# Start-up of the first feed-forward phase: order of the input loads, and the landing and hi/lo split of the first weight unit

A Trainium2 kernel in raw Bass, reviewed for correctness before it was run.

## The reference

~~~python
import jax, jax.numpy as jnp
from jax import lax
import numpy as np
import math
D_MODEL = 1024
BATCH = 1
SEQ = 256
DEPTH = 1
HEAD_DIM = 64
N_HEADS_MOBA = 8
N_HEADS_SB = 8
D_MOBA = N_HEADS_MOBA * HEAD_DIM
D_SB = N_HEADS_SB * HEAD_DIM
MOBA_BLOCK = 256
MOBA_TOP_K = 3
Q_CHUNK = 128
ROPE_THETA = 500000.0
ROPE_DIM = HEAD_DIM // 4
D_FF = 2816
FFN_RES = 0.5
EPS = 1e-6
D_IN = 3 * D_MOBA + 3 * D_SB + 2 * D_MODEL
NEG = -1e30
def rms_norm(x, g):
    x32 = x.astype(jnp.float32)
    y = x32 * lax.rsqrt(jnp.mean(x32 * x32, axis=-1, keepdims=True) + EPS)
    return y.astype(x.dtype) * g
def swiglu(x, w_gate, w_up, w_down):
    return (jax.nn.silu(x @ w_gate) * (x @ w_up)) @ w_down
def partial_rotary(x, positions):
    half = ROPE_DIM // 2
    inv_freq = ROPE_THETA ** (-jnp.arange(half, dtype=jnp.float32) * 2.0 / ROPE_DIM)
    ang = positions.astype(jnp.float32)[:, None, :, None] * inv_freq
    cos = jnp.cos(ang).astype(x.dtype)
    sin = jnp.sin(ang).astype(x.dtype)
    x1, x2, rest = x[..., :half], x[..., half:ROPE_DIM], x[..., ROPE_DIM:]
    return jnp.concatenate([x1 * cos - x2 * sin, x2 * cos + x1 * sin, rest], axis=-1)
def split_heads(x, n):
    b, t, _ = x.shape
    return x.reshape(b, t, n, HEAD_DIM).transpose(0, 2, 1, 3)
def merge_heads(x):
    b, h, t, d = x.shape
    return x.transpose(0, 2, 1, 3).reshape(b, t, h * d)
def moba_attention(q, k, v):
    B, H, T, hd = q.shape
    nb = -(-T // MOBA_BLOCK)
    pad = nb * MOBA_BLOCK - T
    k_pad = jnp.pad(k, ((0, 0), (0, 0), (0, pad), (0, 0)))
    v_pad = jnp.pad(v, ((0, 0), (0, 0), (0, pad), (0, 0)))
    kb = k_pad.reshape(B, H, nb, MOBA_BLOCK, hd)
    vb = v_pad.reshape(B, H, nb, MOBA_BLOCK, hd)
    k_mean = jnp.mean(kb.astype(jnp.float32), axis=3)
    k_sel = min(MOBA_TOP_K, nb)
    scale = hd ** -0.5
    bi = jnp.arange(B)[:, None, None, None]
    hi = jnp.arange(H)[None, :, None, None]
    offs = jnp.arange(MOBA_BLOCK)
    blk_ids = jnp.arange(nb)
    def chunk(c):
        start = c * Q_CHUNK
        qc = lax.dynamic_slice_in_dim(q, start, Q_CHUNK, axis=2)
        t = start + jnp.arange(Q_CHUNK)
        own = start // MOBA_BLOCK
        gate = jnp.einsum('bhqd,bhnd->bhqn', qc.astype(jnp.float32), k_mean)
        gate = jnp.where(blk_ids < own, gate, NEG)
        _, idx = lax.top_k(gate, k_sel)
        valid = idx < own
        ks = kb[bi, hi, idx]
        vs = vb[bi, hi, idx]
        s_sel = jnp.einsum('bhqd,bhqkld->bhqkl', qc, ks).astype(jnp.float32) * scale
        s_sel = jnp.where(valid[..., None], s_sel, NEG).reshape(B, H, Q_CHUNK, k_sel * MOBA_BLOCK)
        k_own = lax.dynamic_index_in_dim(kb, own, axis=2, keepdims=False)
        v_own = lax.dynamic_index_in_dim(vb, own, axis=2, keepdims=False)
        s_own = jnp.einsum('bhqd,bhld->bhql', qc, k_own).astype(jnp.float32) * scale
        pos_own = own * MOBA_BLOCK + offs
        s_own = jnp.where(pos_own[None, :] <= t[:, None], s_own, NEG)
        p = jax.nn.softmax(jnp.concatenate([s_sel, s_own], axis=-1), axis=-1).astype(v.dtype)
        p_sel = p[..., :k_sel * MOBA_BLOCK].reshape(B, H, Q_CHUNK, k_sel, MOBA_BLOCK)
        p_own = p[..., k_sel * MOBA_BLOCK:]
        return (jnp.einsum('bhqkl,bhqkld->bhqd', p_sel, vs)
                + jnp.einsum('bhql,bhld->bhqd', p_own, v_own))
    out = lax.map(chunk, jnp.arange(T // Q_CHUNK))
    return out.transpose(1, 2, 0, 3, 4).reshape(B, H, T, hd)
def stick_breaking_attention(q, k, v):
    B, H, T, hd = q.shape
    scale = hd ** -0.5
    s_pos = jnp.arange(T)
    def chunk(c):
        start = c * Q_CHUNK
        qc = lax.dynamic_slice_in_dim(q, start, Q_CHUNK, axis=2)
        t = start + jnp.arange(Q_CHUNK)
        z = jnp.einsum('bhqd,bhsd->bhqs', qc, k).astype(jnp.float32) * scale
        past = s_pos[None, :] < t[:, None]
        log_fail = jnp.where(past, jax.nn.log_sigmoid(-z), 0.0)
        later = lax.cumsum(log_fail, axis=3, reverse=True) - log_fail
        w = jnp.where(past, jnp.exp(jax.nn.log_sigmoid(z) + later), 0.0)
        return jnp.einsum('bhqs,bhsd->bhqd', w.astype(v.dtype), v)
    out = lax.map(chunk, jnp.arange(T // Q_CHUNK))
    return out.transpose(1, 2, 0, 3, 4).reshape(B, H, T, hd)
def hybrid_mixer(u, positions, w_in, b_gate, w_branch_moba, w_branch_sb, w_out):
    proj = u @ w_in
    cuts = [D_MOBA, 2 * D_MOBA, 3 * D_MOBA, 3 * D_MOBA + D_SB, 3 * D_MOBA + 2 * D_SB,
            3 * D_MOBA + 3 * D_SB, 3 * D_MOBA + 3 * D_SB + D_MODEL]
    q_a, k_a, v_a, q_b, k_b, v_b, g_a, g_b = jnp.split(proj, cuts, axis=-1)
    q_a = partial_rotary(split_heads(q_a, N_HEADS_MOBA), positions)
    k_a = partial_rotary(split_heads(k_a, N_HEADS_MOBA), positions)
    y_a = merge_heads(moba_attention(q_a, k_a, split_heads(v_a, N_HEADS_MOBA)))
    y_b = merge_heads(stick_breaking_attention(split_heads(q_b, N_HEADS_SB),
                                               split_heads(k_b, N_HEADS_SB),
                                               split_heads(v_b, N_HEADS_SB)))
    gates = jax.nn.sigmoid(jnp.concatenate([g_a, g_b], axis=-1) + b_gate)
    gate_a, gate_b = gates[..., :D_MODEL], gates[..., D_MODEL:]
    merged = gate_a * (y_a @ w_branch_moba) + gate_b * (y_b @ w_branch_sb)
    return merged @ w_out
def first_inputs(seed: int = 0) -> dict:
    key = jax.random.key(seed)
    ks = jax.random.split(key, 18)
    def w(k, shape, fan_in):
        return jax.random.normal(k, shape, jnp.float32) * fan_in ** -0.5
    def gain(k):
        return 1.0 + 0.05 * jax.random.normal(k, (DEPTH, D_MODEL), jnp.float32)
    return {
        "x": jax.random.normal(ks[0], (BATCH, SEQ, D_MODEL), jnp.float32),
        "positions": jnp.broadcast_to(jnp.arange(SEQ, dtype=jnp.int32), (BATCH, SEQ)),
        "ffn1_norm": gain(ks[1]),
        "ffn1_w_gate": w(ks[2], (DEPTH, D_MODEL, D_FF), D_MODEL),
        "ffn1_w_up": w(ks[3], (DEPTH, D_MODEL, D_FF), D_MODEL),
        "ffn1_w_down": w(ks[4], (DEPTH, D_FF, D_MODEL), D_FF),
        "mix_norm": gain(ks[5]),
        "w_in": w(ks[6], (DEPTH, D_MODEL, D_IN), D_MODEL),
        "b_gate": 0.02 * jax.random.normal(ks[7], (DEPTH, 2 * D_MODEL), jnp.float32),
        "w_branch_moba": w(ks[8], (DEPTH, D_MOBA, D_MODEL), D_MOBA),
        "w_branch_sb": w(ks[9], (DEPTH, D_SB, D_MODEL), D_SB),
        "w_out": w(ks[10], (DEPTH, D_MODEL, D_MODEL), D_MODEL),
        "ffn2_norm": gain(ks[11]),
        "ffn2_w_gate": w(ks[12], (DEPTH, D_MODEL, D_FF), D_MODEL),
        "ffn2_w_up": w(ks[13], (DEPTH, D_MODEL, D_FF), D_MODEL),
        "ffn2_w_down": w(ks[14], (DEPTH, D_FF, D_MODEL), D_FF),
        "final_norm": 1.0 + 0.05 * jax.random.normal(ks[15], (D_MODEL,), jnp.float32),
    }
def first_block(x, positions, ffn1_norm, ffn1_w_gate, ffn1_w_up, ffn1_w_down, mix_norm, w_in,
              b_gate, w_branch_moba, w_branch_sb, w_out, ffn2_norm, ffn2_w_gate, ffn2_w_up,
              ffn2_w_down, final_norm):
    h = x
    for l in range(DEPTH):
        h = h + FFN_RES * swiglu(rms_norm(h, ffn1_norm[l]), ffn1_w_gate[l], ffn1_w_up[l], ffn1_w_down[l])
        h = h + hybrid_mixer(rms_norm(h, mix_norm[l]), positions, w_in[l], b_gate[l],
                             w_branch_moba[l], w_branch_sb[l], w_out[l])
        h = h + FFN_RES * swiglu(rms_norm(h, ffn2_norm[l]), ffn2_w_gate[l], ffn2_w_up[l], ffn2_w_down[l])
    return rms_norm(h, final_norm)
N_HEADS_FOX = 8
N_HEADS_DSA = 8
N_IDX_HEADS = 8
IDX_DIM = 64
TOPK_MAX = 256
Q_BLOCK = 128
N_BUCKETS = 32
MAX_DISTANCE = 128
NEG_INF = -1e30
FOX_W = N_HEADS_FOX * HEAD_DIM
DSA_W = N_HEADS_DSA * HEAD_DIM
IDX_Q_W = N_IDX_HEADS * IDX_DIM
IN_SPLITS = (FOX_W, FOX_W, FOX_W, N_HEADS_FOX,
             DSA_W, HEAD_DIM, HEAD_DIM,
             IDX_Q_W, IDX_DIM, N_IDX_HEADS,
             D_MODEL, D_MODEL)
IN_WIDTH = 3 * FOX_W + N_HEADS_FOX + DSA_W + 2 * HEAD_DIM + IDX_Q_W + IDX_DIM + N_IDX_HEADS + 2 * D_MODEL
def rms_norm_2(x, g):
    xf = x.astype(jnp.float32)
    y = xf * lax.rsqrt(jnp.mean(xf * xf, axis=-1, keepdims=True) + EPS)
    return (y * g.astype(jnp.float32)).astype(x.dtype)
def swiglu_ffn(x, g, w_gate, w_up, w_down):
    h = rms_norm_2(x, g)
    return (jax.nn.silu(h @ w_gate) * (h @ w_up)) @ w_down
def t5_causal_bucket(rel):
    max_exact = N_BUCKETS // 2
    relf = jnp.maximum(rel, 1).astype(jnp.float32)
    large = max_exact + (jnp.log(relf / max_exact) / math.log(MAX_DISTANCE / max_exact)
                         * (N_BUCKETS - max_exact)).astype(jnp.int32)
    large = jnp.minimum(large, N_BUCKETS - 1)
    return jnp.where(rel < max_exact, rel, large)
def split_columns(z):
    outs, off = [], 0
    for w in IN_SPLITS:
        outs.append(z[..., off:off + w])
        off += w
    return outs
def fox_attention(q, k, v, log_f):
    S = q.shape[1]
    cum = jnp.cumsum(log_f, axis=1).transpose(0, 2, 1)
    scale = HEAD_DIM ** -0.5
    outs = []
    for start in range(0, S, Q_BLOCK):
        end = start + Q_BLOCK
        logits = jnp.einsum('bqhd,bkhd->bhqk', q[:, start:end], k[:, :end]).astype(jnp.float32) * scale
        logits = logits + cum[:, :, start:end, None] - cum[:, :, None, :end]
        qpos = jnp.arange(start, end)[:, None]
        kpos = jnp.arange(end)[None, :]
        logits = jnp.where(kpos <= qpos, logits, NEG_INF)
        p = jax.nn.softmax(logits, axis=-1).astype(v.dtype)
        outs.append(jnp.einsum('bhqk,bkhd->bqhd', p, v[:, :end]))
    return jnp.concatenate(outs, axis=1)
def dsa_attention(q, k, v, q_idx, k_idx, w_idx, rel_bias):
    S = q.shape[1]
    topk = min(TOPK_MAX, S // 4)
    scale = HEAD_DIM ** -0.5
    idx_scale = IDX_DIM ** -0.5
    w = w_idx.astype(jnp.float32) * (N_IDX_HEADS ** -0.5)
    gather = jax.vmap(lambda arr, ind: arr[ind])
    outs = []
    for start in range(0, S, Q_BLOCK):
        end = start + Q_BLOCK
        n_keys = min(S, max(end, topk))
        qpos = jnp.arange(start, end)
        kpos = jnp.arange(n_keys)
        causal = kpos[None, :] <= qpos[:, None]
        s_idx = jax.nn.relu(jnp.einsum('bqhd,bkd->bqhk', q_idx[:, start:end],
                                       k_idx[:, :n_keys]).astype(jnp.float32) * idx_scale)
        score = jnp.einsum('bqhk,bqh->bqk', s_idx, w[:, start:end])
        score = jnp.where(causal[None], score, NEG_INF)
        _, sel = lax.top_k(score, topk)
        valid = sel <= qpos[None, :, None]
        k_sel = gather(k, sel)
        v_sel = gather(v, sel)
        logits = jnp.einsum('bqhd,bqkd->bhqk', q[:, start:end], k_sel).astype(jnp.float32) * scale
        bucket = t5_causal_bucket(jnp.maximum(qpos[None, :, None] - sel, 0))
        bias = rel_bias.astype(jnp.float32)[bucket]
        logits = logits + bias.transpose(0, 3, 1, 2)
        logits = jnp.where(valid[:, None], logits, NEG_INF)
        p = jax.nn.softmax(logits, axis=-1).astype(v.dtype)
        outs.append(jnp.einsum('bhqk,bqkd->bqhd', p, v_sel))
    return jnp.concatenate(outs, axis=1)
def second_inputs(seed: int = 0) -> dict:
    key = jax.random.key(seed)
    ks = jax.random.split(key, 24)
    f32 = jnp.float32
    def dense(k, fan_in, fan_out):
        return jax.random.normal(k, (fan_in, fan_out), f32) * fan_in ** -0.5
    def gain(k, n):
        return 1.0 + 0.02 * jax.random.normal(k, (n,), f32)
    return {
        "x": jax.random.normal(ks[0], (BATCH, SEQ, D_MODEL), f32),
        "ffn1_norm": gain(ks[1], D_MODEL),
        "ffn1_w_gate": dense(ks[2], D_MODEL, D_FF),
        "ffn1_w_up": dense(ks[3], D_MODEL, D_FF),
        "ffn1_w_down": dense(ks[4], D_FF, D_MODEL),
        "mix_norm": gain(ks[5], D_MODEL),
        "w_in": dense(ks[6], D_MODEL, IN_WIDTH),
        "b_forget": 1.0 + 0.1 * jax.random.normal(ks[7], (N_HEADS_FOX,), f32),
        "fox_q_norm": gain(ks[8], HEAD_DIM),
        "fox_k_norm": gain(ks[9], HEAD_DIM),
        "dsa_q_norm": gain(ks[10], HEAD_DIM),
        "dsa_k_norm": gain(ks[11], HEAD_DIM),
        "rel_bias": 0.5 * jax.random.normal(ks[12], (N_BUCKETS, N_HEADS_DSA), f32),
        "w_branch_a": dense(ks[13], FOX_W, D_MODEL),
        "w_branch_b": dense(ks[14], DSA_W, D_MODEL),
        "w_out": dense(ks[15], D_MODEL, D_MODEL),
        "ffn2_norm": gain(ks[16], D_MODEL),
        "ffn2_w_gate": dense(ks[17], D_MODEL, D_FF),
        "ffn2_w_up": dense(ks[18], D_MODEL, D_FF),
        "ffn2_w_down": dense(ks[19], D_FF, D_MODEL),
    }
def second_block(x, ffn1_norm, ffn1_w_gate, ffn1_w_up, ffn1_w_down, mix_norm, w_in, b_forget,
              fox_q_norm, fox_k_norm, dsa_q_norm, dsa_k_norm, rel_bias,
              w_branch_a, w_branch_b, w_out, ffn2_norm, ffn2_w_gate, ffn2_w_up, ffn2_w_down):
    B, S, _ = x.shape
    for _layer in range(DEPTH):
        x = x + 0.5 * swiglu_ffn(x, ffn1_norm, ffn1_w_gate, ffn1_w_up, ffn1_w_down)
        h = rms_norm_2(x, mix_norm)
        (fq, fk, fv, ff, dq, dk, dv, iq, ik, iw, ga, gb) = split_columns(h @ w_in)
        fq = rms_norm_2(fq.reshape(B, S, N_HEADS_FOX, HEAD_DIM), fox_q_norm)
        fk = rms_norm_2(fk.reshape(B, S, N_HEADS_FOX, HEAD_DIM), fox_k_norm)
        fv = fv.reshape(B, S, N_HEADS_FOX, HEAD_DIM)
        log_f = jax.nn.log_sigmoid((ff + b_forget).astype(jnp.float32))
        o_a = fox_attention(fq, fk, fv, log_f).reshape(B, S, FOX_W)
        dq = rms_norm_2(dq.reshape(B, S, N_HEADS_DSA, HEAD_DIM), dsa_q_norm)
        dk = rms_norm_2(dk, dsa_k_norm)
        iq = iq.reshape(B, S, N_IDX_HEADS, IDX_DIM)
        o_b = dsa_attention(dq, dk, dv, iq, ik, iw, rel_bias).reshape(B, S, DSA_W)
        merged = jax.nn.sigmoid(ga) * (o_a @ w_branch_a) + jax.nn.sigmoid(gb) * (o_b @ w_branch_b)
        x = x + merged @ w_out
        x = x + 0.5 * swiglu_ffn(x, ffn2_norm, ffn2_w_gate, ffn2_w_up, ffn2_w_down)
    return x
def setup_inputs(seed=0):
    out = dict(first_inputs(seed))
    for name, value in second_inputs(seed + 1).items():
        if name != "x":
            out[name + "_2"] = value
    return out
def reference(
    x, positions, ffn1_norm, ffn1_w_gate, ffn1_w_up, ffn1_w_down, mix_norm, w_in, b_gate,
    w_branch_moba, w_branch_sb, w_out, ffn2_norm, ffn2_w_gate, ffn2_w_up, ffn2_w_down,
    final_norm, ffn1_norm_2, ffn1_w_gate_2, ffn1_w_up_2, ffn1_w_down_2, mix_norm_2, w_in_2,
    b_forget_2, fox_q_norm_2, fox_k_norm_2, dsa_q_norm_2, dsa_k_norm_2, rel_bias_2,
    w_branch_a_2, w_branch_b_2, w_out_2, ffn2_norm_2, ffn2_w_gate_2, ffn2_w_up_2, ffn2_w_down_2,
):
    x = first_block(
        x, positions, ffn1_norm, ffn1_w_gate, ffn1_w_up, ffn1_w_down, mix_norm, w_in, b_gate,
        w_branch_moba, w_branch_sb, w_out, ffn2_norm, ffn2_w_gate, ffn2_w_up, ffn2_w_down,
        final_norm,
    )
    return second_block(
        x, ffn1_norm_2, ffn1_w_gate_2, ffn1_w_up_2, ffn1_w_down_2, mix_norm_2, w_in_2,
        b_forget_2, fox_q_norm_2, fox_k_norm_2, dsa_q_norm_2, dsa_k_norm_2, rel_bias_2,
        w_branch_a_2, w_branch_b_2, w_out_2, ffn2_norm_2, ffn2_w_gate_2, ffn2_w_up_2,
        ffn2_w_down_2,
    )
_drawn_inputs = setup_inputs
def setup_inputs(seed=0):
    import zlib
    import numpy as np
    out = dict(_drawn_inputs(seed))
    spreads = {}
    factors = {'b_gate': 8.0,
     'ffn1_norm_2': 4.404,
     'mix_norm_2': 3.404,
     'b_forget_2': 41.151,
     'fox_q_norm_2': 8.0,
     'fox_k_norm_2': 8.0,
     'dsa_q_norm_2': 8.0,
     'dsa_k_norm_2': 8.0,
     'ffn2_norm_2': 7.235,
     'rel_bias_2': 3.108}
    for name, (base, spread) in spreads.items():
        noise = np.random.default_rng([zlib.crc32(name.encode()), seed]).standard_normal(out[name].shape)
        drawn = base * np.exp(spread * noise) if base else spread * noise
        out[name] = __import__('jax').numpy.asarray(drawn.astype(out[name].dtype))
    for name, factor in factors.items():
        out[name] = (out[name] * factor).astype(out[name].dtype)
    return out
~~~

## The kernel before

This version passed the check below.

Parts that the change does not touch are left out, as marked.

~~~python
from contextlib import ExitStack
import concourse.bass as bass
from concourse import mybir
F32 = mybir.dt.float32
F32R = mybir.dt.float32r
I32 = mybir.dt.int32
ALU = mybir.AluOpType
ACT = mybir.ActivationFunctionType
AX_X = mybir.AxisListType.X
P = 128
SEQ = 256
DM = 1024
FF = 2816
HD = 64
NH = 8
HW = NH * HD
KC = DM // P
TT = SEQ // P
NB = 512
CH = 256
NCH = FF // CH
EPS = 1e-6
NEG = -1e30
TOPK = min(256, SEQ // 4)
SC = 384
SLOTS = 4
UNIT = 2048
DMAS = 2
FFN_UNITS = 2 * NCH + NCH
PROJ = 10
MIX_UNITS = 2 * PROJ + 4 + 4
BASE = {}
_n = 0
for _ph, _k in (("F0", FFN_UNITS), ("M0", MIX_UNITS), ("F1", FFN_UNITS),
                ("F2", FFN_UNITS), ("M1", MIX_UNITS), ("F3", FFN_UNITS)):
    BASE[_ph] = _n
    _n += _k
UNITS = _n
TILES = {"F0": 0, "M0": 14, "F1": 30, "F2": 44, "M1": 58, "F3": 74}
FFN_OF = {"F0": 0, "F1": 1, "F2": 2, "F3": 3}
PREP_OF = {"F0": 0, "M0": 1, "F1": 2, "F2": 3, "M1": 4, "F3": 5}
NARROW = BASE["M1"] + 2
NW = 208
def steps_of(phase):
    b = BASE[phase]
    if phase[0] == "F":
        s = [[b + 2 * c, b + 2 * c + 1] for c in range(NCH)]
        d = b + 2 * NCH
        return s + [[u for u in (d + i, d + i + 1) if u < d + NCH] for i in range(0, NCH, 2)]
    return [[b + 2 * j, b + 2 * j + 1] for j in range(MIX_UNITS // 2)]
PHASES = ("F0", "M0", "F1", "F2", "M1", "F3")
STEPS = [(ph, i, us) for ph in PHASES for i, us in enumerate(steps_of(ph))]
def next_units(phase, i):
    n = next(k for k, s in enumerate(STEPS) if s[:2] == (phase, i)) + 1
    return STEPS[n][2] if n < len(STEPS) else []
def landed(u):
    n = sum(DMAS + (v in (NARROW, NARROW + 1)) for v in range(u % SLOTS, u + 1, SLOTS))
    return 16 * n
TY_AT = (38, 43)
def items_of(b):
    if b == 0:
        out = [(11, "TR", ("qa", 0)), (11, "TR", ("qa", 1)), (12, "TR", ("ka", 0)), (12, "TR", ("ka", 1))]
        out += [(t, "SM", ("moba", h)) for h, t in enumerate((14, 15, 17, 18, 19, 21, 22, 23))]
        out += [(20, "TR", ("qb", 0)), (20, "TR", ("qb", 1)), (24, "TR", ("kb", 0)), (24, "TR", ("kb", 1))]
        out += [(t, "SB", ("sb", h)) for h, t in enumerate((25, 27, 28, 30, 31, 33, 34, 36))]
        out += [(TY_AT[0], "TY", (0, 0)), (TY_AT[0] + 1, "TY", (0, 1)), (TY_AT[1], "TY", (1, 0)), (TY_AT[1], "TY", (1, 1))]
    else:
        out = [(6, "TR", ("iq", 0)), (7, "TR", ("iq", 1)), (11, "TR", ("kk", 0)), (11, "TR", ("kk", 1)),
               (13, "CU", ())]
        out += [(12 + h, "IX", h) for h in range(NH)]
        out += [(15, "TR", ("fq", 0)), (15, "TR", ("fq", 1)), (19, "TR", ("fk", 0)), (19, "TR", ("fk", 1))]
        out += [(t, "SM", ("fox", h)) for h, t in enumerate((21, 22, 23, 25, 26, 27, 28, 29))]
        out += [(29, "TR", ("dq", 0)), (30, "TR", ("dq", 1))]
        out += [(t, "SM", ("dsa", h)) for h, t in enumerate(range(32, 40))]
        out += [(TY_AT[0], "TY", (0, 0)), (TY_AT[0] + 1, "TY", (0, 1)), (TY_AT[1], "TY", (1, 0)), (TY_AT[1], "TY", (1, 1))]
    return sorted(out, key=lambda x: x[0])
# ... lines 77 to 104 left out
ITEMS, FLAT = plan()
HEADS = [it for it in FLAT if it.kind in ("SM", "SB")]
SM_AT = dict(soft=1, turn=2, out=3, norm=4)
SB_AT = dict(clamp=1, keep=2, sum=3, weigh=4, out=5, norm=6)
LAST_SLOT = 48
INV_FREQ = [500000.0 ** (-k * 2.0 / 16) for k in range(8)]
C_ID, C_CAUSAL, C_PAST, C_ONE, C_LE, C_GE, C_ALL = 0, 128, 512, 896, 1024, 1152, 1280
def build(nc, a, out):
    ctx = ExitStack()
    with ctx:
        def sb(name, shape, dt=F32):
            return ctx.enter_context(nc.sbuf_tensor(name, shape, dt))
        def sem(name):
            return ctx.enter_context(nc.semaphore(name))
        bank = [ctx.enter_context(nc.psum_tensor(f"bank{i}", [P, NB], F32)) for i in range(8)]
# ... lines 120 to 131 left out
        with hid:
            hT_hi = hid.enter_context(nc.sbuf_tensor("hT_hi", [P, FF // P, SEQ], F32R))
            hT_lo = hid.enter_context(nc.sbuf_tensor("hT_lo", [P, FF // P, SEQ], F32R))
        mix = ctx.enter_context(ExitStack())
        def mb(name, shape, dt=F32):
            return mix.enter_context(nc.sbuf_tensor(name, shape, dt))
# ... lines 138 to 140 left out
        with turned_a:
            yT_a_hi, yT_a_lo = (turned_a.enter_context(nc.sbuf_tensor(n, [P, HW // P, SEQ], F32R))
# ... lines 143 to 149 left out
        with split_soft:
            soft_hi, soft_lo = ([split_soft.enter_context(nc.sbuf_tensor(f"{n}{i}", [P, SC], F32R)) for i in range(2)]
# ... lines 152 to 155 left out
        with late:
            kT_b = late.enter_context(nc.sbuf_tensor("kT_b", [P, HW // P, SEQ], F32))
            v_b = late.enter_context(nc.sbuf_tensor("v_b", [P, TT, HW], F32))
            tri_r = late.enter_context(nc.sbuf_tensor("tri_r", [P, 2 * P], F32R))
            b_row = [late.enter_context(nc.sbuf_tensor(f"b_row{i}", [P, NB], F32)) for i in range(2)]
# ... lines 161 to 188 left out
        cosr = cols(16)
        sinr = cols(16)
        posf = cols(2)
        bfor = cols(8)
        guess = [sb("guess", [P, 16], I32), pool_cols[:, 4, :].bitcast(I32)]
        posi = gate[:, 1, 2 * SC:2 * SC + 2].bitcast(I32)
        ki = gate[:, 1, 2 * SC + 2:2 * SC + 18].bitcast(I32)
        hs = [[gate[:, 1, DM + (2 * i + t) * CH:DM + (2 * i + t + 1) * CH] for t in range(TT)] for i in range(2)]
        gsil = [gate[:, 0, DM + t * CH:DM + (t + 1) * CH] for t in range(TT)]
        onehot = gate[0:32, 1, 0:SC]
        gain_zf = gate[:, 1, 0:DM]
        tri_ge = gate[:, 1, DM:DM + P]
        lag_rows = gate[0:NH, 1, SC:2 * SC]
        raw_in = [sem(f"raw_in{i}") for i in range(SLOTS)]
        hi_done = sem("hi_done")
        lo_done = sem("lo_done")
        unit_used = sem("unit_used")
        tile_done = sem("tile_done")
        x_in = [sem("x_in0"), sem("x_in1")]
        ident_in = sem("ident_in")
        const_in = sem("const_in")
        gain_in = sem("gain_in")
        gained = sem("gained")
        x_turned = sem("x_turned")
        xT_hi_done = sem("xT_hi_done")
        xT_lo_done = sem("xT_lo_done")
        squared = sem("squared")
        rstd_done = sem("rstd_done")
        silu_done = sem("silu_done")
        h_done = sem("h_done")
        h_turned = sem("h_turned")
        hT_hi_done = sem("hT_hi_done")
        hT_lo_done = sem("hT_lo_done")
        evac_act = sem("evac_act")
        evac_dve = sem("evac_dve")
        rows_ready = sem("rows_ready")
        dq_ready = sem("dq_ready")
# ... lines 226 to 273 left out
        bias_rows = nc.dram_tensor("bias_rows", [NH, P, SC], F32).ap()
# ... lines 275 to 279 left out
        proj_at = [[512 * j for j in range(PROJ)],
                   [2184, None, 0, 512, 1024, 1544, 2768, 3280, 3792, 4304]]
        gains = ["ffn1_norm", "mix_norm", "ffn2_norm", "final_norm",
                 "ffn1_norm_2", "mix_norm_2", "ffn2_norm_2"]
        GAIN_OF = {"F0": 0, "M0": 1, "F1": 2, "Z": 3, "F2": 4, "M1": 5, "F3": 6}
        Q_FFN = [(0, 0), (0, 1), (1, 0), (1, 1)]
        Q_MIX = [(0, 0), (1, 0), (0, 1), (1, 1)]
        PREV = dict(zip(PHASES[1:], PHASES))
        NEXT = dict(zip(PHASES, PHASES[1:]))
        EARLY = {"M0": 1, "F1": 2, "F2": 1, "M1": 1, "F3": 2}
        def quarters(ph):
            return Q_MIX if ph in ("F0", "F1", "F3") else Q_FFN
        def turn_banks(ph):
            return [4, 5, 6, 7] if ph in ("F0", "F1", "F3") else [0, 1, 6, 7]
        def acc_bank(ph, tt, n):
            return bank[2 + 2 * tt + n] if ph[0] == "F" else bank[2 * n + tt]
        def wait_quarter(eng, ph, q):
            if ph[0] == "F":
                if q < 3:
                    eng.wait_ge(tile_done, TILES[ph] + NCH + q + 1)
                else:
                    eng.wait_ge(unit_used, BASE[ph] + FFN_UNITS)
            elif q % 2 == 0:
                eng.wait_ge(tile_done, TILES[ph] + PROJ + 4 + q // 2 + 1)
            else:
                eng.wait_ge(unit_used, BASE[ph] + MIX_UNITS - 2 + 2 * (q // 2))
        def wait_chunk(eng, ph, j, tt):
            if tt == 0:
                eng.wait_ge(tile_done, TILES[ph] + j + 1)
            else:
                eng.wait_ge(unit_used, BASE[ph] + 2 * j + 2)
        def head_bank(it):
            return bank[6 + it.m % 2]
        def rsqrt(eng, link, who, dst, src, n, mean):
            v, y, t = (z[:, 0:n] for z in newton[who])
            y0 = guess[who][:, 0:n]
            link(eng.tensor_scalar(v, src, mean, EPS, ALU.mult, ALU.add))
            link(eng.tensor_scalar(y0, v.bitcast(I32), -0.5, float(0x5F3759DF), ALU.mult, ALU.add))
            link(eng.tensor_scalar(v, v, -0.5, None, ALU.mult))
            y0 = y0.bitcast(F32)
            for k in range(3):
                y1 = dst if k == 2 else y
                link(eng.tensor_tensor(t, y0, y0, ALU.mult))
                link(eng.tensor_tensor(t, t, v, ALU.mult))
                if who == 0:
                    ins = eng.scalar_tensor_tensor(y1, t, 1.5, y0, ALU.add, ALU.mult)
                else:
                    link(eng.tensor_scalar(t, t, 1.5, None, ALU.add))
                    ins = eng.tensor_tensor(y1, t, y0, ALU.mult)
                if k < 2:
                    link(ins)
                y0 = y1
            return ins
        def head_norm(eng, link, who, src, dst, n):
            sums = (hss, hss_p)[who]
            tmp = gate[:, :, 3 * NB:3 * NB + n * HD]
            link(eng.tensor_tensor(tmp, src, src, ALU.mult))
            v = sums[:, 0:TT * n].rearrange("p (t h) -> p t h", t=TT)
            if who == 0:
# ... lines 339 to 346 left out
            link(rsqrt(eng, link, who, sums[:, 0:TT * n], sums[:, 0:TT * n], TT * n, 1.0 / HD))
            for tt in range(TT):
                ins = eng.tensor_tensor(dst[:, tt, :].rearrange("p (h d) -> p h d", d=HD),
                                        src[:, tt, :].rearrange("p (h d) -> p h d", d=HD),
                                        sums[:, tt * n:(tt + 1) * n].rearrange("p (h o) -> p h o", o=1)
                                        .to_broadcast([P, n, HD]), ALU.mult)
            return ins
        block = ctx.enter_context(nc.Block())
        MIX_IN = 16 * 10
        @block.sync
        def _(sp):
            def load_x(n):
                c = slice(n * NB, (n + 1) * NB)
                for tt in range(TT):
                    sp.dma_start(x[:, tt, c], a["x"][0, tt * P:(tt + 1) * P, c]).then_inc(x_in[n], 16)
            def free(u, i=0, k=0):
                if u >= SLOTS:
                    sp.wait_ge(lo_done, u + k * i - SLOTS + 1)
            def put(u, dst, src):
                sp.dma_start(dst, src).then_inc(raw_in[u % SLOTS], 16)
            def load_gate_up(f, c, hf, u, i=0, k=0):
                free(u, i, k)
                slot = raw[u % SLOTS][:].rearrange("p (k n) -> p k n", k=4)
                for s in range(2):
                    w = a[ffn_w[f][s]].rearrange("(k p) (c n) -> p k c n", p=P, n=CH)
                    put(u, slot[:, :, s * CH:(s + 1) * CH], w[:, 4 * hf:4 * hf + 4, c, :])
            def load_rows(w, u, r0, rows, c0, width):
                free(u)
                slot = raw[u % SLOTS][:, 0:rows * width].rearrange("p (k n) -> p k n", k=rows)
                w = w.rearrange("(k p) n -> p k n", p=P)
                h = rows // 2
                for s in range(2):
                    put(u, slot[:, s * h:(s + 1) * h, :], w[:, r0 + s * h:r0 + (s + 1) * h, c0:c0 + width])
            def load_narrow(u, hf):
                free(u)
                slot = raw[u % SLOTS][:, 0:4 * NW].rearrange("p (k n) -> p k n", k=4)
                w = a["w_in_2"].rearrange("(k p) n -> p k n", p=P)[:, 4 * hf:4 * hf + 4, :]
                put(u, slot[:, :, 0:8], w[:, :, 1536:1544])
                put(u, slot[:, :, 8:136], w[:, :, 2056:2184])
                put(u, slot[:, :, 136:208], w[:, :, 2696:2768])
            for ph in PHASES:
                u0 = BASE[ph]
                if ph[0] == "F":
                    f = FFN_OF[ph]
                    for c in range(1):
                        for hf in range(2):
                            load_gate_up(f, c, hf, u0 + 2 * c + hf)
                            if ph == "F0":
                                load_x(hf)
                    if ph == "F0":
                        load_gate_up(f, 1, 0, u0 + 2)
                        load_gate_up(f, 1, 1, u0 + 3)
                        load_gate_up(f, 2, 0, u0 + 4)
                        load_gate_up(f, 2, 1, u0 + 5)
                        first = 3
                    else:
                        first = 1
                    n = (NCH - first) // 2
                    with sp.Fori(0, n) as i:
                        for j in range(4):
                            load_gate_up(f, first + j // 2 + 2 * i, j % 2, u0 + 2 * first + j, i, 4)
                    for d in range(NCH):
                        load_rows(a[ffn_w[f][2]], u0 + 2 * NCH + d, 2 * d, 2, 0, DM)
                    continue
                b = int(ph[1])
                w_in = a[("w_in", "w_in_2")[b]]
                for j in range(PROJ):
                    for hf in range(2):
                        if proj_at[b][j] is None:
                            load_narrow(u0 + 2 * j + hf, hf)
                        else:
# ... lines 418 to 424 left out
            for q, (tt, n) in enumerate(Q_FFN):
                sp.wait_ge(gained, 4 * 7 + q + 1)
                sp.dma_start(out[0, tt * P:(tt + 1) * P, n * NB:(n + 1) * NB],
                             x[:, tt, n * NB:(n + 1) * NB]).then_inc(stored, 16)
            sp.wait_ge(stored, 16 * 4)
        @block.gpsimd
        def _(pool):
# ... lines 432 to 443 left out
            pool.dma_start(lgt[0:32, 0:NH], a["rel_bias_2"]).then_inc(table_in, 16)
            pool.wait_ge(hi_done, 4)
            pool.dma_start(const[:, P:], a["consts"][:, P:C_GE]).then_inc(const_in, 16)
            for m in range(1, 7):
# ... lines 448 to 451 left out
                if m == 1:
                    pool.wait_ge(vrow_sb, 1)
                    pool.dma_start(bias_rows, lag_rows.rearrange("h (o c) -> h o c", o=1).to_broadcast([NH, P, SC]))\
                        .then_inc(vrow_out, 16)
                    pool.wait_ge(unit_used, BASE["F0"] + FFN_UNITS)
                    pool.dma_start(tri_ge, a["consts"][:, C_GE:]).then_inc(tri_in, 16)
                    for g in range(4):
# ... lines 459 to 487 left out
        def _(act):
            chain = [0]
            def link(ins):
                chain[0] += 1
                ins.then_inc(act_chain, 1)
                act.wait_ge(act_chain, chain[0])
            def split_hi(u, i=0, k=0):
                n = 4 * NW if u in (NARROW, NARROW + 1) else UNIT
                act.wait_ge(raw_in[u % SLOTS], landed(u) + 16 * DMAS * (k // SLOTS) * i)
                if u >= SLOTS:
                    act.wait_ge(unit_used, u + k * i - SLOTS + 1)
                act.activation(w_hi[u % SLOTS][:, 0:n], raw[u % SLOTS][:, 0:n], ACT.Copy).then_inc(hi_done, 1)
            def turned_hi(ph, qs):
                for q in qs:
                    tt, n = quarters(ph)[q]
                    act.wait_ge(x_turned, 4 * PREP_OF[ph] + q + 1)
                    act.activation(xT_hi[:, 4 * n:4 * n + 4, tt * P:(tt + 1) * P],
                                   bank[turn_banks(ph)[q]][:].rearrange("p (k t) -> p k t", k=4),
                                   ACT.Copy).then_inc(xT_hi_done, 1)
            def square(g, after):
                for tt in range(TT):
# ... lines 509 to 520 left out
                else:
                    square(g, (4 * g + 2, 4 * g + 4))
            def silu(ph, c, i=0):
                for tt in range(TT):
                    if tt == 0:
                        act.wait_ge(tile_done, TILES[ph] + c + 2 * i + 1)
                    else:
                        act.wait_ge(unit_used, BASE[ph] + 2 * c + 2 + 4 * i)
                    g = GAIN_OF[ph]
                    act.activation(gsil[tt], bank[2 * (c % 2) + tt][:, 0:CH], ACT.Silu,
                                   scale=rstd[:, 2 * g + tt:2 * g + tt + 1]).then_inc(silu_done, 1)
            def hidden_hi(ph, c, i=0):
                act.wait_ge(h_turned, NCH * FFN_OF[ph] + c + 2 * i + 1)
                act.activation(hT_hi[:, bass.ds(2 * c + 4 * i, 2), :],
                               bank[6 + c % 2][:].rearrange("p (k t) -> p k t", k=2), ACT.Copy).then_inc(hT_hi_done, 1)
            def ffn(ph):
                u0 = BASE[ph]
                if ph == "F0":
                    split_hi(u0)
                    turned_hi(ph, (0, 1))
                    split_hi(u0 + 1)
                    turned_hi(ph, (2, 3))
                else:
                    turned_hi(ph, range(4))
                split_hi(u0 + 2)
                squares(ph)
                split_hi(u0 + 3)
                act.wait_ge(rstd_done, GAIN_OF[ph] + 1)
                with act.Fori(0, (NCH - 1) // 2) as i:
                    for j in range(2):
                        silu(ph, j, i)
                        split_hi(u0 + 4 + 2 * j, i, 4)
                        hidden_hi(ph, j, i)
                        split_hi(u0 + 5 + 2 * j, i, 4)
                for s in range(NCH, NCH + 6):
                    us = next_units(ph, s)
                    if s == NCH:
                        silu(ph, NCH - 1)
                    for u in us[:1]:
                        split_hi(u)
                    if s == NCH:
                        hidden_hi(ph, NCH - 1)
                    for u in us[1:]:
                        split_hi(u)
                    if ph == "F0" and s == NCH + 1:
                        act.wait_ge(vrow_mm, 1)
                        act.activation(lag_rows, bank[1][0:NH, 0:SC], ACT.Copy).then_inc(vrow_sb, 1)
                    if ph == "F0" and s == NCH + 2:
                        act.wait_ge(ang_done, 1)
                        act.activation(sinr, sinr, ACT.Sin).then_inc(sin_done, 1)
                        act.activation(cosr, cosr, ACT.Sin).then_inc(sin_done, 1)
            def mixer(b):
# ... lines 573 to 579 left out
                def evac(j):
                    def mv(dst, src, last=False):
                        ins = act.activation(dst, src, ACT.Copy, scale=r(tt))
                        if last:
                            ins.then_inc(evac_act, 1)
                    if j == 0:
                        act.wait_ge(rstd_done, g + 1)
                    for tt in range(TT):
                        src = bank[2 * (j % 2) + tt]
                        wait_chunk(act, ph, j, tt)
                        if b == 0:
                            if j in (2, 5):
                                mv((v_a, v_b)[j // 3][:, tt, :], src[:], True)
                            else:
                                c0 = HW * (j % 3)
                                mv(xg[:, tt, c0:c0 + HW], src[:], True)
                        elif j == 1:
                            mv(lgf[:, 8 * tt:8 * tt + 8], src[:, 0:8])
                            mv(xg[:, tt, 512:576], src[:, 8:72])
                            mv(dv[:, tt, :], src[:, 72:136])
                            mv(xg[:, tt, 640:704], src[:, 136:200])
                            mv(xg[:, tt, 704:768], src[:, 136:200])
                            mv(ifw[:, 8 * tt:8 * tt + 8], src[:, 200:208], True)
# ... lines 603 to 612 left out
                def turn(it):
# ... lines 614 to 617 left out
                    S = bank[4 + it.i % 2]
                    t = slice(tt * P, (tt + 1) * P)
                    full = S[:].rearrange("p (k t) -> p k t", k=4)
                    if name == "cu":
                        act.activation(ncum_hi[:], S[0:NH, 0:SEQ], ACT.Copy, scale=-1.0).then_inc(cum_hi, 1)
                        return
                    elif name == "kk":
# ... lines 625 to 644 left out
                def copy_turned(it):
                    act.wait_ge(turned, it.m + 1)
                    if it.m >= 2:
                        act.wait_ge(head_out, it.m - 1)
                    act.activation(probT[it.m % 2][:], head_bank(it)[:, 0:SC], ACT.Copy).then_inc(copied, 1)
                def sb_softplus(it):
                    act.wait_ge(clamped, it.sbs + 1)
# ... lines 652 to 664 left out
                def y_turned(it):
# ... lines 666 to 669 left out
                    act.activation(yT_hi[br][:, :, tt * P:(tt + 1) * P],
                                   bank[4 + it.i % 2][:].rearrange("p (k t) -> p k t", k=4),
                                   ACT.Copy).then_inc(y_hi, 1)
                for slot in range(LAST_SLOT):
                    j, q = divmod(slot, 4)
# ... lines 675 to 688 left out
                    if b == 0 and slot == 13:
                        act.wait_ge(tri_in, 16)
                        act.activation(tri_r[:, P:2 * P], ones, ACT.Copy)
                        act.activation(tri_r[:, 0:P], tri_ge, ACT.Copy).then_inc(tri_done, 1)
                    for it in ITEMS[b]:
                        if slot - it.slot == 1 and it.kind in ("TR", "CU"):
# ... lines 695 to 717 left out
                for q, (tt, n) in enumerate(Q_MIX):
                    act.wait_ge(m_turned, 4 * b + q + 1)
                    act.activation(xT_hi[:, 4 * n:4 * n + 4, tt * P:(tt + 1) * P],
                                   bank[4 + q][:].rearrange("p (k t) -> p k t", k=4), ACT.Copy).then_inc(mT_hi, 1)
                    if tt == 1:
                        split_hi(late_units[n])
                for u in next_units(ph, 13):
                    split_hi(u)
            act.preload_act_table_set("silu_and_others")
            act.dma_start(gain[0][:, 0:NB], a[gains[0]][0:NB].partition_broadcast(P)).then_inc(x_in[0], 16)
            act.dma_start(ident, a["consts"][:, 0:P]).then_inc(ident_in, 16)
            act.dma_start(gain[0][:, NB:], a[gains[0]][NB:].partition_broadcast(P)).then_inc(x_in[1], 16)
            ffn("F0")
            mixer(0)
            ffn("F1")
# ... lines 733 to 736 left out
        def _(dve):
            chain = [0]
            def link(ins):
                chain[0] += 1
                ins.then_inc(dve_chain, 1)
                dve.wait_ge(dve_chain, chain[0])
            def split_lo(u, i=0, k=0):
                n = 4 * NW if u in (NARROW, NARROW + 1) else UNIT
                dve.wait_ge(hi_done, u + k * i + 1)
                s = u % SLOTS
                dve.tensor_tensor(w_lo[s][:, 0:n], raw[s][:, 0:n], w_hi[s][:, 0:n], ALU.subtract).then_inc(lo_done, 1)
            def residual(ph, q):
                prev = PREV.get(ph)
# ... lines 750 to 755 left out
                                                  1.0 if prev[0] == "M" else 0.5, x[:, tt, c], ALU.mult, ALU.add))
                w = gain_zf if ph == "F2" else gain[g % 2][:]
                dve.tensor_tensor(xg[:, tt, c], x[:, tt, c], w[:, c], ALU.mult).then_inc(gained, 1)
            def turned_lo(ph, q):
                tt, n = quarters(ph)[q]
                dve.wait_ge(xT_hi_done, 4 * PREP_OF[ph] + q + 1)
                t = slice(tt * P, (tt + 1) * P)
                dve.tensor_tensor(xT_lo[:, 4 * n:4 * n + 4, t],
                                  bank[turn_banks(ph)[q]][:].rearrange("p (k t) -> p k t", k=4),
                                  xT_hi[:, 4 * n:4 * n + 4, t], ALU.subtract).then_inc(xT_lo_done, 1)
            def seam(ph):
                g = GAIN_OF[ph]
                if g:
                    dve.wait_ge(gain_in, 16 * g)
                if ph == "F2":
                    link(dve.tensor_tensor(gain_zf, gain[1][:], gain[0][:], ALU.mult))
                if ph == "F0":
                    for h in range(2):
                        split_lo(h)
                        turned_lo(ph, 2 * h)
                        turned_lo(ph, 2 * h + 1)
                    return
                order = ("r0", "r1", "r2", "l0", "l1", "r3", "l2", "l3") if quarters(ph) == Q_MIX else \
                        ("r0", "r1", "l0", "r2", "l1", "r3", "l2", "l3")
                for what in order:
                    (residual if what[0] == "r" else turned_lo)(ph, int(what[1]))
            def rms(g):
                dve.wait_ge(squared, 2 * (g + 1))
                rsqrt(dve, link, 0, rstd[:, 2 * g:2 * g + 2], ss[:, 2 * g:2 * g + 2], 2, 1.0 / DM).then_inc(rstd_done, 1)
                dve.wait_ge(rstd_done, g + 1)
            def two_norms():
                r3, r4 = rstd[:, 6:8], rstd[:, 8:10]
                for tt in range(TT):
                    dve.wait_ge(squared, 6 + tt + 1)
                    dve.tensor_tensor(x[:, tt, :], x[:, tt, :], gain[1][:], ALU.mult).then_inc(gained, 2)
                dve.wait_ge(squared, 8)
                link(dve.tensor_scalar(mean_sq, ss[:, 6:8], 1.0 / DM, EPS, ALU.mult, ALU.add))
# ... lines 793 to 799 left out
            def scale_x():
                for tt in range(TT):
                    ins = dve.tensor_scalar(x[:, tt, :], x[:, tt, :], rstd[:, 6 + tt:7 + tt], None, ALU.mult)
                link(ins)
            def hidden(ph, c, i=0):
                g = GAIN_OF[ph]
                for tt in range(TT):
                    dve.wait_ge(silu_done, 2 * NCH * FFN_OF[ph] + 2 * c + tt + 1 + 4 * i)
                    dve.scalar_tensor_tensor(hs[c % 2][tt], bank[2 * (c % 2) + tt][:, CH:2 * CH],
                                             rstd[:, 2 * g + tt:2 * g + tt + 1], gsil[tt],
                                             ALU.mult, ALU.mult).then_inc(h_done, 1)
            def hidden_lo(ph, c, i=0):
                dve.wait_ge(hT_hi_done, NCH * FFN_OF[ph] + c + 2 * i + 1)
                k = bass.ds(2 * c + 4 * i, 2)
                dve.tensor_tensor(hT_lo[:, k, :], bank[6 + c % 2][:].rearrange("p (k t) -> p k t", k=2),
                                  hT_hi[:, k, :], ALU.subtract).then_inc(hT_lo_done, 1)
            def ffn(ph):
                u0 = BASE[ph]
                seam(ph)
                split_lo(u0 + 2)
                if ph == "F2":
                    two_norms()
                else:
                    rms(GAIN_OF[ph])
                split_lo(u0 + 3)
                with dve.Fori(0, (NCH - 1) // 2) as i:
                    for j in range(2):
                        hidden(ph, j, i)
                        split_lo(u0 + 4 + 2 * j, i, 4)
                        hidden_lo(ph, j, i)
                        split_lo(u0 + 5 + 2 * j, i, 4)
                for s in range(NCH, NCH + 6):
                    us = next_units(ph, s)
# ... lines 833 to 858 left out
            def mixer(b):
# ... lines 860 to 898 left out
                def log_f():
                    dve.wait_ge(lnf, 1)
                    dve.scalar_tensor_tensor(lgf, lgf, 0.0, lgt, ALU.min, ALU.subtract).then_inc(rows_ready, 1)
                def gate_rows(j):
                    for tt in range(TT):
# ... lines 904 to 909 left out
                def soften(it):
# ... lines 911 to 922 left out
                    link(dve.tensor_reduce(rowmax[:, k + 1:k + 2], s[:, P:SC], AX_X, ALU.max))
                    dve.tensor_scalar(rowmax[:, k:k + 2], rowmax[:, k:k + 2], -1.0, None, ALU.mult).then_inc(maxed, 1)
                def finish_head(it):
                    br = 0 if it.what[0] in ("moba", "fox") else 1
                    h = it.what[1]
                    O = head_bank(it)[:, SC:NB]
# ... lines 929 to 940 left out
                def sb_clamp(it):
# ... lines 942 to 948 left out
                    dve.wait_ge(read_d, it.read)
                    dve.tensor_scalar(soft[it.m % 2][:], s[:], 30.0, None, ALU.min).then_inc(clamped, 1)
                def sb_keep(it):
                    dve.wait_ge(softplus, it.sbs + 1)
# ... lines 953 to 956 left out
                    link(dve.tensor_copy(hi[:], t[:]))
                    dve.tensor_tensor(lo[:], t[:], hi[:], ALU.subtract).then_inc(kept, 1)
                def sb_weigh(it):
                    dve.wait_ge(turned, it.m + 1)
# ... lines 961 to 999 left out
                def cum_lo(it):
                    dve.wait_ge(cum_hi, 1)
                    dve.scalar_tensor_tensor(ncum_lo[:], bank[4 + it.i % 2][0:NH, 0:SEQ], -1.0, ncum_hi[:],
                                             ALU.mult, ALU.subtract).then_inc(read_d, 1)
                def y_turned(it):
                    br, tt = it.what
                    dve.wait_ge(y_hi, 4 * b + 2 * br + tt + 1)
                    t = slice(tt * P, (tt + 1) * P)
                    dve.tensor_tensor(yT_lo[br][:, :, t], bank[4 + it.i % 2][:].rearrange("p (k t) -> p k t", k=4),
                                      yT_hi[br][:, :, t], ALU.subtract).then_inc(read_d, 1)
                def merge(br, qs=range(4)):
                    for q in qs:
# ... lines 1012 to 1074 left out
                def merged_lo(q):
# ... lines 1076 to 1078 left out
                    dve.tensor_tensor(xT_lo[:, 4 * n:4 * n + 4, t],
                                      bank[4 + q][:].rearrange("p (k t) -> p k t", k=4),
                                      xT_hi[:, 4 * n:4 * n + 4, t], ALU.subtract).then_inc(mT_lo, 1)
                split_lo(u0 + 24)
                merged_lo(0)
# ... lines 1084 to 1104 left out
        def _(pe):
            def three(dst, st, hi, lo, mhi, mlo, start, stop):
                pe.matmul(dst, st(hi), mhi, start=start, stop=False)
                pe.matmul(dst, st(hi), mlo, start=False, stop=False)
                return pe.matmul(dst, st(lo), mhi, start=False, stop=stop)
            def rows(u, width, k4, col=0, n=NB):
                o = k4 * width + col
                return w_hi[u % SLOTS][:, o:o + n], w_lo[u % SLOTS][:, o:o + n]
            def four(u, tt, dst, k0, first, last, n=NB, hi=xT_hi, lo=xT_lo):
                for k4 in range(4):
                    mh, ml = rows(u, n, k4, 0, n)
# ... lines 1116 to 1150 left out
            def first_chunk(ph, tt, hf):
                pe.wait_ge(lo_done, BASE[ph] + hf + 1)
                pe.wait_ge(xT_lo_done, 4 * PREP_OF[ph] + quarters(ph).index((tt, hf)) + 1)
                chunk_tile(ph, 0, hf, tt)
            def chunk(ph, c, hf, i=0):
                pe.wait_ge(lo_done, BASE[ph] + 2 * c + hf + 1 + 4 * i)
                for tt in range(TT):
                    chunk_tile(ph, c, hf, tt, i)
# ... lines 1159 to 1165 left out
            def ffn(ph):
# ... lines 1167 to 1172 left out
                for d in range(NCH):
                    u = BASE[ph] + 2 * NCH + d
                    pe.wait_ge(lo_done, u + 1)
                    pe.wait_ge(hT_lo_done, NCH * FFN_OF[ph] + d + 1)
                    for q, (tt, n) in enumerate(Q_FFN):
# ... lines 1178 to 1192 left out
            def mixer(b):
# ... lines 1194 to 1205 left out
                def turn(it):
# ... lines 1207 to 1221 left out
                    S = score_bank(it)
# ... lines 1223 to 1244 left out
                def scores(it):
# ... lines 1246 to 1248 left out
                    S = score_bank(it)
# ... lines 1250 to 1269 left out
                def turn_probs(it):
                    pe.wait_ge(exped, it.softs + 1)
                    B = turn_free(it)
# ... lines 1273 to 1275 left out
                def sb_sum(it):
                    pe.wait_ge(tri_done, 1)
                    pe.wait_ge(kept, it.sbs + 1)
                    B = turn_free(it)
# ... lines 1280 to 1285 left out
                def head(it):
# ... lines 1287 to 1293 left out
                    O = head_bank(it)[:, SC:NB]
# ... lines 1295 to 1297 left out
                def y_turn(it):
# ... lines 1299 to 1301 left out
                    S = score_bank(it)
# ... lines 1303 to 1305 left out
                def project(j, hf, tt):
                    u = u0 + 2 * j + hf
                    pe.wait_ge(lo_done, u + 1)
                    n = NB if proj_at[b][j] is not None else NW
                    if j == 0:
# ... lines 1311 to 1323 left out
                def branch(br, q):
                    n, tt = divmod(q, 2)
                    u = u0 + 20 + 2 * br + n
                    pe.wait_ge(lo_done, u + 1)
                    ty = [t for t in ITEMS[b] if t.kind == "TY" and t.what == (br, tt)][0]
                    pe.wait_ge(read_d, ty.read)
# ... lines 1330 to 1367 left out
                def output(n, hf, tt):
                    u = u0 + 24 + 2 * n + hf
                    pe.wait_ge(lo_done, u + 1)
                    pe.wait_ge(mT_lo, 4 * b + Q_MIX.index((tt, hf)) + 1)
                    m = four(u, tt, bank[2 * n + tt][:], 4 * hf, hf == 0, hf == 1)
# ... lines 1373 to 1417 left out
def kernel(**inputs):
# ... lines 1419 to 1425 left out
    for name, v in {**inputs, **shape_only}.items():
# ... lines 1427 to 1430 left out
        aps[name] = nc.dram_tensor("in_" + name, v.shape, mybir.dt.from_np(v.dtype), kind="ExternalInput").ap()
    o = nc.dram_tensor("result", (1, SEQ, DM), F32, kind="ExternalOutput").ap()
# ... lines 1433 to 1436 left out
~~~

## The change

The change shortens the start of phase F0. The first half of `x` is loaded ahead of any weight, the second half directly after weight unit 0, and unit 0's gate columns signal their own semaphore `first_half`. The Scalar engine can then round the gate half into `w_hi[0]`, and the Vector engine can form its remainder in `w_lo[0]`, while the up half is still in flight. `landed` is lowered by one DMA for slot 0, because the gate load of unit 0 no longer counts on `raw_in[0]`.

~~~diff
--- before.py
+++ after.py
@@ -54,9 +54,9 @@
     n = next(k for k, s in enumerate(STEPS) if s[:2] == (phase, i)) + 1
     return STEPS[n][2] if n < len(STEPS) else []
 def landed(u):
     n = sum(DMAS + (v in (NARROW, NARROW + 1)) for v in range(u % SLOTS, u + 1, SLOTS))
-    return 16 * n
+    return 16 * (n - (u % SLOTS == 0))
 TY_AT = (38, 43)
 def items_of(b):
     if b == 0:
         out = [(11, "TR", ("qa", 0)), (11, "TR", ("qa", 1)), (12, "TR", ("ka", 0)), (12, "TR", ("ka", 1))]
@@ -203,8 +203,10 @@
         hi_done = sem("hi_done")
         lo_done = sem("lo_done")
         unit_used = sem("unit_used")
         tile_done = sem("tile_done")
+        first_half = sem("first_half")
+        first_half_hi = sem("first_half_hi")
         x_in = [sem("x_in0"), sem("x_in1")]
         ident_in = sem("ident_in")
         const_in = sem("const_in")
         gain_in = sem("gain_in")
@@ -307,8 +309,12 @@
             if tt == 0:
                 eng.wait_ge(tile_done, TILES[ph] + j + 1)
             else:
                 eng.wait_ge(unit_used, BASE[ph] + 2 * j + 2)
+        def gate_half(t):
+            return t[:].rearrange("p (k n) -> p k n", k=4)[:, :, 0:CH]
+        def up_half(t):
+            return t[:].rearrange("p (k n) -> p k n", k=4)[:, :, CH:2 * CH]
         def head_bank(it):
             return bank[6 + it.m % 2]
         def rsqrt(eng, link, who, dst, src, n, mean):
             v, y, t = (z[:, 0:n] for z in newton[who])
@@ -361,16 +367,17 @@
                     sp.dma_start(x[:, tt, c], a["x"][0, tt * P:(tt + 1) * P, c]).then_inc(x_in[n], 16)
             def free(u, i=0, k=0):
                 if u >= SLOTS:
                     sp.wait_ge(lo_done, u + k * i - SLOTS + 1)
-            def put(u, dst, src):
-                sp.dma_start(dst, src).then_inc(raw_in[u % SLOTS], 16)
+            def put(u, dst, src, signal=None):
+                sp.dma_start(dst, src).then_inc(signal or raw_in[u % SLOTS], 16)
             def load_gate_up(f, c, hf, u, i=0, k=0):
                 free(u, i, k)
                 slot = raw[u % SLOTS][:].rearrange("p (k n) -> p k n", k=4)
                 for s in range(2):
                     w = a[ffn_w[f][s]].rearrange("(k p) (c n) -> p k c n", p=P, n=CH)
-                    put(u, slot[:, :, s * CH:(s + 1) * CH], w[:, 4 * hf:4 * hf + 4, c, :])
+                    put(u, slot[:, :, s * CH:(s + 1) * CH], w[:, 4 * hf:4 * hf + 4, c, :],
+                        first_half if u == 0 and s == 0 else None)
             def load_rows(w, u, r0, rows, c0, width):
                 free(u)
                 slot = raw[u % SLOTS][:, 0:rows * width].rearrange("p (k n) -> p k n", k=rows)
                 w = w.rearrange("(k p) n -> p k n", p=P)
@@ -389,11 +396,13 @@
                 if ph[0] == "F":
                     f = FFN_OF[ph]
                     for c in range(1):
                         for hf in range(2):
+                            if ph == "F0" and hf == 0:
+                                load_x(0)
                             load_gate_up(f, c, hf, u0 + 2 * c + hf)
-                            if ph == "F0":
-                                load_x(hf)
+                            if ph == "F0" and hf == 0:
+                                load_x(1)
                     if ph == "F0":
                         load_gate_up(f, 1, 0, u0 + 2)
                         load_gate_up(f, 1, 1, u0 + 3)
                         load_gate_up(f, 2, 0, u0 + 4)
@@ -535,9 +544,12 @@
                                bank[6 + c % 2][:].rearrange("p (k t) -> p k t", k=2), ACT.Copy).then_inc(hT_hi_done, 1)
             def ffn(ph):
                 u0 = BASE[ph]
                 if ph == "F0":
-                    split_hi(u0)
+                    act.wait_ge(first_half, 16)
+                    act.activation(gate_half(w_hi[0]), gate_half(raw[0]), ACT.Copy).then_inc(first_half_hi, 1)
+                    act.wait_ge(raw_in[0], landed(0))
+                    act.activation(up_half(w_hi[0]), up_half(raw[0]), ACT.Copy).then_inc(hi_done, 1)
                     turned_hi(ph, (0, 1))
                     split_hi(u0 + 1)
                     turned_hi(ph, (2, 3))
                 else:
@@ -770,9 +782,16 @@
                 if ph == "F2":
                     link(dve.tensor_tensor(gain_zf, gain[1][:], gain[0][:], ALU.mult))
                 if ph == "F0":
                     for h in range(2):
-                        split_lo(h)
+                        if h == 0:
+                            dve.wait_ge(first_half_hi, 1)
+                            dve.tensor_tensor(gate_half(w_lo[0]), gate_half(raw[0]), gate_half(w_hi[0]), ALU.subtract)
+                            dve.wait_ge(hi_done, 1)
+                            dve.tensor_tensor(up_half(w_lo[0]), up_half(raw[0]), up_half(w_hi[0]), ALU.subtract)\
+                                .then_inc(lo_done, 1)
+                        else:
+                            split_lo(1)
                         turned_lo(ph, 2 * h)
                         turned_lo(ph, 2 * h + 1)
                     return
                 order = ("r0", "r1", "r2", "l0", "l1", "r3", "l2", "l3") if quarters(ph) == Q_MIX else \
~~~

## The check

The check is the build for the chip, then a run in the instruction-level simulator with its race detector on. The run must end, and the outputs must be finite and agree with the reference within bounds. The ways it can end:

A. it passes
B. a data race: two accesses to the same memory (SBUF, PSUM or DRAM) that nothing orders, a PSUM bank conflict among them
C. a semaphore race: a wait that different increments can meet, or an increment or clear that is not ordered with a wait and can change what the wait sees
D. deadlock or hang: instructions wait on each other for ever, whether the build finds the cycle, the simulator stops, or the run times out
E. NaN or inf turns up in an output or on the way
F. wrong values: finite, but they differ from the reference by more than the check allows
G. a read of memory that was never written or still holds another tile's data, or an access out of bounds
H. the build refuses the kernel: no space, an operand or instruction that the hardware rules do not allow, or a check of the builder such as low-precision accumulation
I. the chip stops the program with an error

## The review, before the run

**Counts on `raw_in[0]`.** This is the riskiest place, because every later unit in slot 0 depends on it. Unit 0 now puts 16 on `raw_in[0]` (up half) and 16 on `first_half` (gate half).
- `landed(0)` is 16 * (2 - 1) = 16, which is met.
- For unit 4, n = 4 and `landed(4)` = 48. The semaphore receives 16 + 32 = 48.
- In the Scalar loop the wait grows by `16 * DMAS * (k // SLOTS) * i`, which is 32 a trip. Each trip loads one further slot-0 unit of two DMAs, so the offset of -16 stays constant.
- The three-DMA units are `NARROW` = 129 and 130, in slots 1 and 2, so the correction does not meet them. Slots 1 to 3 keep their old values.

**Can another increment meet those waits?** The next load into slot 0 is unit 4, and `free(4)` waits for `lo_done` >= 1. That increment follows the Vector wait on `hi_done` 1, which follows the Scalar wait on `raw_in[0]`. Nothing else can reach 16 early. `first_half` has one DMA and one wait of 16. The Trainium skill's page "DMA: Bandwidth & Descriptors" says only the full 16 means the data has landed and warns against two DMAs in flight sharing a count. Here each half has its own semaphore.

**Selection of the signal.** `first_half if u == 0 and s == 0 else None` uses a Python integer `u`, also inside `Fori`. Only F0's first call has `u == 0`. `signal or raw_in[...]` needs a truthy semaphore handle, which an ordinary object is.

**`raw[0]`.** The DMA writes the up half while Scalar reads the gate half. The ranges are columns 0:256 and 256:512 of each 512-wide row, so they are disjoint but interleaved. The earlier version already had this shape: Scalar writes `xT_hi[:, 0:4, 128:256]` while Vector may read `xT_hi[:, 0:4, 0:128]`, with nothing ordering them. The detector therefore does not work on bounding intervals. Reuse by unit 4 comes after `lo_done` 1, which covers both Vector reads and, through `first_half_hi` and `hi_done`, both Scalar reads.

**`w_hi[0]`.** Scalar writes gate, then up. Vector reads gate after `first_half_hi` 1 and up after `hi_done` 1. The Tensor engine reads after `lo_done` 1, which is transitively after both writes. `split_hi(4)` overwrites only after `unit_used` 1.

**`w_lo[0]`.** The gate subtract carries no increment; the up subtract on the same engine increments `lo_done`. The kernel already relies on an increment on the last of several instructions of one engine, in `scale_x` (Vector) and in `evac` with `last` (Scalar). The two writes are disjoint and neither reads the other, so no `link` is needed.

**Cumulative counters.** `hi_done` and `lo_done` still rise by exactly one for unit 0. `pool.wait_ge(hi_done, 4)`, `split_lo` and `free` keep their meaning.

**Load order and `x_in`.** Each `load_x(n)` is still called once and gives 32 on `x_in[n]`, beside the 16 from the gain DMA. These SP loads have no wait before them, since `free` is empty for `u < 4`.

**Deadlock.** Scalar waits for two unconditional DMAs before its first x work. Vector waits only on those Scalar instructions before `turned_lo`. The first two transposes behind `x_turned` do not need weights. No new cycle appears.

**Shapes and build.** `gate_half` and `up_half` view 2048 columns as 4 x 512, exactly the layout `load_gate_up` writes. Together they cover all of the slot, so nothing is left unwritten. Dtypes match the old full-width instructions, and 3-D operands of these dtypes are already used for `xT_hi` and `xT_lo`. Two more semaphores are unlikely to exceed the limit.

**Numerics.** The same rounding and subtraction run element by element, in two pieces.

The place deserving least trust is the change to `landed`, together with any direct wait on `raw_in[0]` in lines not shown. The visible uses are `split_hi` and the new wait on `landed(0)` in Scalar's `ffn`, and their arithmetic closes. Second is the interleaved concurrent access, closed by the `xT_hi` precedent.

Chances: A 93%, B 2.5%, C 1%, D 1.5%, E 0.3%, F 0.5%, G 0.5%, H 0.6%, I 0.1%.

Forecast: A

## The result

The version passed the check.

## Which parts matter

Each of these was run through the same check:

- the change without its part at lines 539 to 774 (from `split_hi(u0)`) of the kernel before: passed the check

## Why

The version passed. The place with most to lose is the count on `raw_in[0]`, since every later slot-0 unit waits on it.

**The count.** Unit 0's gate load now signals `first_half`, so `raw_in[0]` gets one increment of 16 from unit 0 instead of two. `return 16 * (n - (u % SLOTS == 0))` takes exactly that one away.
- Unit 0 waits for 16 and gets 16. Unit 4 waits for 48 and gets 16 + 32.
- Inside the Scalar loop the wait grows by `16 * DMAS * (k // SLOTS) * i`, 32 a trip, and each trip loads one two-DMA unit into that slot, so the deficit stays at 16.
- `NARROW` is 129, so the three-DMA units 129 and 130 lie in slots 1 and 2.

Two slips would break this (not run).
- Without the lowering, Scalar would stop early in `ffn("F0")` at `raw_in[0]` >= 32, with 16 delivered. Vector would then stop at `hi_done` 1. SP would come to unit 4 and stop in `free` at `lo_done` >= 1, an increment that needs Vector, which needs Scalar. The remaining 16 could only come from unit 4.
- With the lowering but the gate load still on `raw_in[0]`, Scalar would stop at `first_half` >= 16, which nothing would raise. With `split_hi(u0)` back in place of that wait as well, unit 0's wait of 16 and unit 4's wait of 48 could each be met with one half of that unit still in flight.

**Gate half of `raw[0]`.** `act.wait_ge(first_half, 16)` stands before the gate read and `act.wait_ge(raw_in[0], landed(0))` before the up read, each with a semaphore fed by a single DMA at that point. Had both halves shared one semaphore with a wait of 16, increments of either could have met it (not run).

**`w_hi[0]` and `w_lo[0]`.** Vector's gate subtract follows `first_half_hi`, its up subtract follows `hi_done`. Only the up subtract raises `lo_done`, and it comes second in the one Vector stream, so `lo_done` 1 stands for both pieces. Putting that increment on the gate subtract would have let `free(4)` pass, and unit 4 overwrite `raw[0]`, before both halves had been read (not run). `hi_done` and `lo_done` still rise once for unit 0, so `pool.wait_ge(hi_done, 4)`, `split_lo` and `free` keep their meaning.

**Arithmetic.** `gate_half` and `up_half` cover the 4 x 512 layout between them, and rounding and subtraction go element by element, so the values are the same.

**What the run with a part left out says.** Without lines 539 to 774 the code goes back to `split_hi(u0)` and `split_lo(h)`. Scalar then waits only for `raw_in[0]` >= 16, the up half, and reads all of `raw[0]`; no printed line of that version waits on `first_half`. It passed too. So the check does not show that the `first_half` wait is needed.

One reading comes from the Trainium skill's page "DMA: Bandwidth & Descriptors". A semaphore increment lands after every earlier write of its own DMA engine. Both halves span 128 partitions and so use all 16 engines, and the gate half is issued first from SP, so the up half's 16 would cover it. Whether the simulator models this, or simply orders or times the two DMAs so, is not settled.

No run shows how much time the change saves, if any.

## On a chip

The simulator also passed the version in which Scalar reads the gate columns after only the up half's signal, so its pass does not show that the `first_half` wait is needed, and a chip run of that version remains open. The full version does not lean on that order, because each half's read waits for that half's own full count of 16, which the Trainium skill's page "DMA: Bandwidth & Descriptors" names as the point where the data has landed. That `lo_done` on the second of two Vector subtracts also covers the first rests on the code's earlier use of the same form, in `scale_x`; no chip run is shown.

## The review in hindsight

The forecast was right. The deciding step was the count on `raw_in[0]`: 16 for unit 0, 48 for unit 4, 32 more each loop trip, and units 129 and 130 outside slot 0. It was followed by the check that `free(4)` keeps unit 4's increments from meeting unit 0's wait.

The `xT_hi` comparison was reasonable evidence on the interleaved access, since the printed lines of the earlier passing version leave Scalar's second write and Vector's first read of that tensor unordered; it concerns two engines, not a DMA and an engine. The sentence "The detector therefore does not work on bounding intervals" remains an inference about the tool; the pass agrees with it.

One matter was not examined: whether the up half's signal alone already covers the gate half, both being 16-engine DMAs issued in order from SP. The run without the Scalar and Vector parts passed, so a gate read placed behind the up half's signal alone goes unnoticed by the check. That does not affect the forecast.

## What to carry to other kernels

When one DMA's increment is moved off a counting semaphore, recompute every later wait on it, including waits whose threshold grows inside a loop, and check that the deficit is constant and confined to the right slot. Give each piece that is consumed separately, while another is in flight, its own semaphore and wait for the full count of all its DMAs, which is 16 here for a piece loaded by one DMA. Do not take a simulator pass as proof that a new wait is needed: here the same check also passed with that wait left out.
